# A change to a kernel

A Trainium2 kernel in raw Bass. Each change is traced through the code before it is run; then its result is given, and at the end why.

## The inputs

From the reference program:

~~~python
D_MODEL = 1024
BATCH = 1
SEQ = 256
DEPTH = 2
DEC_BATCH = 8
DEC_SEQ = 8
PAST_LEN = 2048
PAGE_SIZE = 128
A_HEADS = 8
A_HEAD = 64
A_WIDTH = A_HEADS * A_HEAD
LORA_W = 64
LORA_A = 64
LORA_G = 160
SHIFT_W = 3 * A_WIDTH + LORA_W + LORA_A + LORA_G
A_SPLITS = [A_WIDTH, 2 * A_WIDTH, 3 * A_WIDTH, 3 * A_WIDTH + LORA_W, 3 * A_WIDTH + LORA_W + LORA_A]
GN_EPS_A = 64e-5
B_HEADS = 8
B_DK = 64
B_DV = 128
B_QK = B_HEADS * B_DK
B_V = B_HEADS * B_DV
RET_W = 2 * B_QK + 2 * B_V
RET_CHUNK = 128
ROPE_BASE = 10000.0
GN_EPS_B = 1e-5
IN_W = SHIFT_W + RET_W + 2 * D_MODEL
D_FF = -(-8 * D_MODEL // (3 * 256)) * 256
RMS_EPS = 1e-6
kernel_name = 'hybrid_rwkv7_retention_decoder'
_drawn_inputs = setup_inputs
def setup_inputs(seed: int = 0) -> dict:
    key = jax.random.key(seed)
    ks = jax.random.split(key, 32)
    f32 = jnp.float32
    nrm = lambda k, shape, s: jax.random.normal(k, shape, f32) * s
    gain = lambda k, shape: 1.0 + 0.05 * jax.random.normal(k, shape, f32)
    return {
        'x_prompt': nrm(ks[0], (BATCH, SEQ, D_MODEL), 1.0),
        'x_sample': nrm(ks[1], (DEC_BATCH, DEC_SEQ, D_MODEL), 1.0),
        'state_wkv': nrm(ks[2], (DEPTH, DEC_BATCH, A_HEADS, A_HEAD, A_HEAD), 0.1),
        'state_ret': nrm(ks[3], (DEPTH, DEC_BATCH, B_HEADS, B_DK, B_DV), 0.1),
        'state_shift': nrm(ks[4], (DEPTH, DEC_BATCH, SHIFT_W), 1.0),
        'norm_mix_pre': gain(ks[5], (DEPTH, D_MODEL)),
        'w_in': nrm(ks[6], (DEPTH, D_MODEL, IN_W), D_MODEL ** -0.5),
        'mu_shift': jax.random.uniform(ks[7], (DEPTH, SHIFT_W), f32),
        'w0': jax.random.uniform(ks[8], (DEPTH, A_WIDTH), f32, -6.0, 0.0),
        'lora_w_up': nrm(ks[9], (DEPTH, LORA_W, A_WIDTH), 0.5 * LORA_W ** -0.5),
        'a0': nrm(ks[10], (DEPTH, A_WIDTH), 0.3),
        'lora_a_up': nrm(ks[11], (DEPTH, LORA_A, A_WIDTH), 0.5 * LORA_A ** -0.5),
        'lora_g_up': nrm(ks[12], (DEPTH, LORA_G, A_WIDTH), LORA_G ** -0.5),
        'k_k': 0.85 + 0.02 * jax.random.normal(ks[13], (DEPTH, A_WIDTH), f32),
        'k_a': gain(ks[14], (DEPTH, A_WIDTH)),
        'r_k': nrm(ks[15], (DEPTH, A_HEADS, A_HEAD), 0.1),
        'gn_a_gain': gain(ks[16], (DEPTH, A_WIDTH)),
        'gn_a_bias': nrm(ks[17], (DEPTH, A_WIDTH), 0.02),
        'w_out_a': nrm(ks[18], (DEPTH, A_WIDTH, D_MODEL), A_WIDTH ** -0.5),
        'gn_b_gain': gain(ks[19], (DEPTH, B_V)),
        'gn_b_bias': nrm(ks[20], (DEPTH, B_V), 0.02),
        'w_out_b': nrm(ks[21], (DEPTH, B_V, D_MODEL), B_V ** -0.5),
        'w_o': nrm(ks[22], (DEPTH, D_MODEL, D_MODEL), D_MODEL ** -0.5),
        'norm_mix_post': gain(ks[23], (DEPTH, D_MODEL)),
        'norm_ffn_pre': gain(ks[24], (DEPTH, D_MODEL)),
        'w_ffn_gate': nrm(ks[25], (DEPTH, D_MODEL, D_FF), D_MODEL ** -0.5),
        'w_ffn_up': nrm(ks[26], (DEPTH, D_MODEL, D_FF), D_MODEL ** -0.5),
        'w_ffn_down': nrm(ks[27], (DEPTH, D_FF, D_MODEL), D_FF ** -0.5),
        'norm_ffn_post': gain(ks[28], (DEPTH, D_MODEL)),
    }
def setup_inputs(seed=0):
    import zlib
    import numpy as np
    out = dict(_drawn_inputs(seed))
    spreads = {}
    factors = {'gn_a_bias': 3.285, 'gn_b_bias': 2.971}
    for name, (base, spread) in spreads.items():
        noise = np.random.default_rng([zlib.crc32(name.encode()), seed]).standard_normal(out[name].shape)
        drawn = base * np.exp(spread * noise) if base else spread * noise
        out[name] = __import__('jax').numpy.asarray(drawn.astype(out[name].dtype))
    for name, factor in factors.items():
        out[name] = (out[name] * factor).astype(out[name].dtype)
    return out
~~~

## The kernel

This version passes the check below. Parts that the changes do not touch are left out, as marked.

~~~python
import numpy as np
import concourse.bass as bass
from concourse import mybir
from concourse.alu_op_type import AluOpType as ALU
from contextlib import ExitStack
DEPTH, D, KT = 2, 1024, 8
TP, NSEQ, SEQ_S = 256, 8, 8
TS = NSEQ * SEQ_S
T = TP + TS
HP, C = 4, 64
NST = HP + 1
NCHUNK = TP // C
DFF = 2816
FK = DFF // 128
A_W, B_QK, B_V = 512, 512, 1024
# ... lines 16 to 18 left out
T_ZA, T_QK, T_V, T_GATE, T_GAB = 0, 15, 23, 31, 39
# ... lines 20 to 24 left out
X_GROUP_OF = [i for i, (a, b) in enumerate(X_GROUPS) for _ in range(a, b)]
DECAY = float(np.exp(-0.5))
# ... lines 27 to 31 left out
    PV[_n] = (sum(w for _, w in PV.values()), _w)
NPV = sum(w for _, w in PV.values())
# ... lines 34 to 41 stand in the diff
    + [("lora", i) for i in range(4, 8)] + [("za", 9), ("kk", 0)] + [("lora", i) for i in range(8, 12)] \
    + [("za", j) for j in range(10, 13)] + [("sum", 0)] + [("za", 13), ("za", 14)]
SAMPLE = NCHUNK
SEQ = [("w", 0), ("u", 0), ("ys", 0), ("w", 1), ("u", 1), ("ys", 1), ("as0", SAMPLE), ("w", 2), ("as1", SAMPLE), ("u", 2),
       ("as2", SAMPLE), ("ys", 2), ("as3", SAMPLE), ("w", 3), ("w", SAMPLE), ("u", 3), ("u", SAMPLE), ("ys", 3), ("y", SAMPLE),
       ("s0", SAMPLE), ("s1", SAMPLE), ("s2", SAMPLE), ("s3", SAMPLE)]
# ... lines 48 to 51 left out
TAIL_USES = [n for n in TAIL if n[0] not in ("s", "gate")]
SEQ_AT = {n: i + 1 for i, n in enumerate(SEQ)}
EVAC = [q for n in SEQ if n[0] not in ("as0", "as1", "as2") for q in ([("state", n[1]), n] if n[0] == "ys" else [n])]
EVAC_AT = {n: i + 1 for i, n in enumerate(EVAC)}
# ... lines 56 to 58 left out
OPS_AT = {n: i + 1 for i, n in enumerate(OPS)}
def seq_place(name, c):
    if c == SAMPLE:
        return {"w": (3, 0), "u": (3, 256), "y": (2, 0)}[name]
    return {"w": (0, 0), "u": (0, 256), "y": (1, 0), "s": (1, 256)}[name]
FILL = (2, 2, 1)
N_ROUNDS = 5 * NST + HP * 14 + 5
ACT_STEPS, DVE_STEPS = 13, 236
def program(nc, x_t, wts, pvec, lora, shift0, fixed, rmask, trig, rconst, wkv_st, ret_d, ret_t,
            y_t, wkv_p, wkv_s, ret_p, ret_s, shift_o):
    F32, F32R = mybir.dt.float32, mybir.dt.float32r
    ACT = mybir.ActivationFunctionType
    AX = mybir.AxisListType
    ctx = ExitStack()
    with ctx:
# ... lines 74 to 78 left out
        def at(name, kb, cols, dt=F32):
            assert kb * KB + cols * 4 <= 126 * KB
            return nc.alloc_sbuf_tensor_at(name, [128, cols], dt, offset=int(arena_base + kb * KB))
# ... lines 82 to 89 left out
        fx = sb("fx", NFX)
# ... lines 91 to 101 left out
        tok = at("tok", 50, 2560)
# ... lines 103 to 113 left out
        v_f = [at("v_f0", 109, T), at("v_f1", 110.25, T)]
# ... lines 115 to 118 left out
        ret0 = at("ret0", 20, 4096)
        rc_small = at("rc_small", 3.75, NRC - R_DQ)
# ... lines 121 to 133 stand in the diff
        y_out, sq8 = at("y_out", 85, 8 * T), at("sq8", 95, 8 * T)
        tmp1 = at("tmp1", 106, T)
# ... lines 136 to 138 left out
        dense = [ctx.enter_context(nc.psum_tensor(f"dense{i}", [128, 512], F32)) for i in range(3)]
        core = [ctx.enter_context(nc.psum_tensor(f"core{i}", [128, 512], F32)) for i in range(5)]
# ... lines 141 to 149 left out
        def many(n, *names, unit=1):
            return [Signal(name, n, unit) for name in names]
# ... lines 152 to 161 left out
        dve_step, = many(DVE_STEPS, "dve_step")
# ... lines 163 to 168 left out
        rcs_loaded, dmask_loaded = many(1, "rcs_loaded", "dmask_loaded", unit=16)
# ... lines 170 to 177 left out
        zpad_edge, shift_copied, lora_act, cum_ready, exp_ready, kk_sq = many(
            1, "zpad_edge", "shift_copied", "lora_act", "cum_ready", "exp_ready", "kk_sq")
# ... lines 180 to 186 stand in the diff
        kk_root, root_a = many(1, "kk_root", "root_a")
        kk_made, = many(HP, "kk_made")
# ... lines 189 to 193 left out
        seq_done, = many(len(SEQ), "seq_done")
        seq_evac, = many(len(EVAC), "seq_evac")
# ... lines 196 to 202 stand in the diff
        root_b, yb_done = many(HP, "root_b", "yb_done")
        f_ready, silu_ready = many(FK, "f_ready", "silu_ready")
# ... lines 205 to 233 left out
        def ch(t, c, lo=0, hi=T):
            return t[:, c * T + lo:c * T + hi]
        def stream(t, s):
            if s < HP:
                return t[:, s * T:s * T + TP].rearrange("p (m t) -> p m t", m=4)
            return c4(t)[:, :, TP:T]
# ... lines 240 to 245 left out
        def h4(t, w=C):
# ... lines 247 to 252 stand in the diff
        ident, blk, perm, ones = (fx[:, o:o + 128] for o in (F_ID, F_BLK, F_PERM, F_ONES))
        i2 = fx[:, F_I2:F_I2 + C]
# ... lines 255 to 259 left out
        def mask(o):
            return bc(mk[:, o:o + C], 1, 4)
# ... lines 262 to 273 left out
        before = [max([i for i in range(n) if rounds[i][2] == rounds[n][2]], default=-1) for n in range(len(rounds))]
# ... lines 275 to 279 left out
        def _(sp):
# ... lines 281 to 287 left out
            sp.wait_ge(*x_done(DEPTH - 1, len(X_GROUPS)))
# ... lines 289 to 305 left out
        def _(act):
            act.dma_start(fx[:, :], fixed).then_inc(fixed_loaded, 16)
            act.dma_start(pv[:, :].rearrange("p (d n) -> p d n", d=DEPTH), pvec.rearrange("d p n -> p d n")).then_inc(vec_loaded, 16)
# ... lines 309 to 324 left out
            def high_all(upto):
                while made[0] <= min(upto, DEPTH * NT - 1):
# ... lines 327 to 330 left out
                    act.activation(w_hi[n % RING][:, :], w_raw[n % RING][:, :], ACT.Copy).then_inc(hi_ready.sem, 1)
# ... lines 332 to 335 left out
            act.activation(root[:, :], core[0][:, 0:T], ACT.Ln, bias=fx[:, F_EPS:F_EPS + 1], scale=1.0 / D).then_inc(root_log, 1)
            act.wait_ge(root_log, 1)
            act.activation(root[:, :], root[:, :], ACT.Exp, scale=-0.5).then_inc(x_rooted.sem, 1)
            for layer in range(DEPTH):
# ... lines 340 to 359 left out
                for c in range(KT):
                    act.wait_ge(*h_scaled(layer, c + 1))
                    act.activation(ch(h_hi, c), ch(y_out, c), ACT.Copy).then_inc(h_high.sem, 1)
                def za(j):
# ... lines 364 to 367 left out
                    ps = dense[j % 3]
                    act.activation(zpad[:, j * ZW + 1:j * ZW + 1 + TP], ps[:, 0:TP], ACT.Copy)
                    act.activation(zpad[:, j * ZW + 1 + TP:(j + 1) * ZW].rearrange("p (s t) -> p s t", s=NSEQ)[:, :, 1:],
                                        ps[:, TP:T].rearrange("p (s t) -> p s t", s=NSEQ), ACT.Copy).then_inc(dense_evac_a.sem, 1)
                def lora_out(n):
# ... lines 373 to 380 left out
                    ps = core[n % 5][:, 0:T]
# ... lines 382 to 388 left out
                def keys(_):
                    act.wait_ge(*zs_ready(layer, 7))
                    for i in range(HP):
                        act.activation(ch(kk, i), ch(zs, 3 + i), ACT.Copy, scale=vec("k_k", i)).then_inc(kk_made.sem, 1)
# ... lines 393 to 397 left out
                def qk(j):
                    act.wait_ge(*finished(layer, j))
                    high(j + RING)
                    act.activation(ch(qk_raw, j - T_QK), dense[j % 3][:, 0:T], ACT.Copy).then_inc(dense_evac_a.sem, 1)
# ... lines 402 to 415 left out
                for n, (name, lv, s) in enumerate(rounds):
                    if name in ("vt", "tok"):
                        act.wait_ge(*round_done(layer, n + 1))
                        if name == "vt":
                            act.activation(pairs(v_st, s, C), core[s][:, 0:256].rearrange("p (m c) -> p m c", m=4), ACT.Copy).then_inc(evac_s.sem, 1)
                        else:
                            act.activation(pairs(tok, s, 128), core[s][:, :].rearrange("p (m c) -> p m c", m=4), ACT.Copy).then_inc(evac_s.sem, 1)
                act.wait_ge(*round_evac(layer, N_ROUNDS))
                act.dma_start(cos_sin[:, :], trig).then_inc(trig_loaded.sem, 16)
                for i in range(4):
                    to, of = 32 * i, 32 * (i ^ 1)
                    act.dma_start(qk_rot[to:to + 32, :], qk_raw[of:of + 32, :]).then_inc(qk_swapped.sem, 16)
                for j in range(T_V, T_GATE + 1):
                    if j < T_GATE:
                        act.wait_ge(*finished(layer, j))
                        high(j + RING)
                        if j >= T_V + 2:
                            act.wait_ge(*v_turned(layer, j - T_V - 1))
                        act.activation(v_f[j % 2][:, :], dense[j % 3][:, 0:T], ACT.Copy).then_inc(v_feat.sem, 1)
# ... lines 435 to 444 stand in the diff
                act.dma_start(wkv_p[layer], s_st[:, :]).then_inc(wkvp_stored.sem, 16)
                act.wait_ge(*seq_evac(layer, EVAC_AT["y", SAMPLE]))
                act.dma_start(dmask[:, :], rconst[:, 0:R_DQ]).then_inc(dmask_loaded.sem, 16)
# ... lines 448 to 471 left out
                act.dma_start(ret0[:, :], ret_d[layer]).then_inc(ret0_loaded.sem, 16)
                nxt = T_GATE + 4
                gates(nxt - 1, nxt)
                def roots_b(hp):
                    tables(LN_EXP)
                    for par in range(2):
                        act.wait_ge(*var_b(layer, 2 * hp + par + 1))
                        ins = act.activation(ch(sq_b, 2 * hp + par), core[3 + par][:, 0:T], ACT.Ln, bias=eps(2), scale=1.0 / 128)
# ... lines 480 to 482 left out
                    s2 = sq_b[:, 2 * hp * T:(2 * hp + 2) * T]
                    act.activation(s2, s2, ACT.Exp, scale=-0.5).then_inc(root_b.sem, 1)
                for hp in range(HP):
                    for par in range(2):
# ... lines 487 to 492 stand in the diff
                    nxt += sum(FILL)
                    act.wait_ge(*ret_upd_evac(layer, 2 * hp + 2))
                    for par in range(2):
                        act.dma_start(ret_s[layer, 2 * hp + par], ret_tb[par][:, :]).then_inc(rets_stored[par].sem, 16)
                assert nxt == T_WOA
                act.dma_start(ret_p[layer], retp[:, :]).then_inc(retp_stored.sem, 16)
                roots_b(HP - 1)
                for i in range(8):
                    if i % 2 == 0:
                        act.wait_ge(*yb_done(layer, i // 2 + 1))
                    act.activation(ch(h_hi, i), ch(o_b, i), ACT.Copy).then_inc(yb_high.sem, 1)
                    high(T_WOA + 2 + i // 2)
                high(T_WO + 2 - 1)
                def project_out(before, after, group0, gain):
                    for c in range(8):
# ... lines 508 to 511 left out
                        act.activation(ch(y_out, c), bank(g)[:, 0:T], ACT.Copy, scale=vec(gain, c)).then_inc(dense_evac_a.sem, 1)
# ... lines 513 to 517 left out
                for c in range(KT):
                    act.wait_ge(*x_mixed(layer, X_GROUP_OF[c] + 1))
                    act.activation(ch(h_hi, c), ch(x, c), ACT.Copy, scale=vec("ffn_pre", c)).then_inc(h_high.sem, 1)
# ... lines 521 to 540 left out
            for s in (shift_stored, wkvs_stored, wkvp_stored, retp_stored, *rets_stored):
                act.wait_ge(s.sem, DEPTH * s.per_layer * 16)
        @block.vector
        def _(dve):
# ... lines 545 to 553 left out
            for layer in range(DEPTH):
                vec = vec_of(layer)
                steps = [0]
                def link(ins):
                    steps[0] += 1
                    ins.then_inc(dve_step.sem, 1)
                    dve.wait_ge(*dve_step(layer, steps[0]))
# ... lines 561 to 563 left out
                def norm_add(k, added, lows, after=None):
                    for c in range(KT):
                        dve.wait_ge(*y_squared(layer, (k - 1) * KT + c + 1))
                        if c:
                            ins = dve.tensor_tensor(acc[:, :], ch(sq8, 0) if c == 1 else acc[:, :], ch(sq8, c), ALU.add)
# ... lines 569 to 576 left out
                    for i, (lo, hi) in enumerate(X_GROUPS):
# ... lines 578 to 580 left out
                        dve.tensor_tensor(xs, xs, y, ALU.add).then_inc(added.sem, 1)
# ... lines 582 to 604 left out
                dve.tensor_copy(zcols[:, :, 1 + TP::1 + SEQ_S], shift_in[:, :].rearrange("p (c s) -> p c s", c=ZA)).then_inc(zpad_edge.sem, 1)
                dve.wait_ge(*zpad_edge(layer, 1))
                link(dve.tensor_scalar(one_minus_ka[:, :], vec("k_a", 0, HP), -1.0, 1.0, ALU.mult, ALU.add))
                def shifted(j):
# ... lines 609 to 615 left out
                    dve.scalar_tensor_tensor(ch(zs, j, TP, T).rearrange("p (s t) -> p s t", s=NSEQ), seqs(diff), vec("mu", j), seqs(z),
                        ALU.mult, ALU.add).then_inc(zs_ready.sem, 1)
# ... lines 618 to 633 left out
                dve.tensor_copy(shift_out[:, :].rearrange("p (c s) -> p c s", c=ZA), zcols[:, :, TP::1 + SEQ_S]).then_inc(shift_copied.sem, 1)
# ... lines 635 to 649 left out
                def both(out_of, a, b, last=True):
                    for lo, hi, s0, s1 in ((0, TP, 0, HP), (TP, T, HP, NST)):
                        u, v = (t[:, :, lo:hi].rearrange("p h (m c) -> p h m c", c=C) for t in (a, b))
                        ins = dve.tensor_tensor(out_of(s0, s1), u, v, ALU.mult)
# ... lines 654 to 666 left out
                both(in_st(k_st), c4(zk), pn4, last=False).then_inc(k_ready.sem, 1)
# ... lines 668 to 677 left out
                both(in_st(b_st), c4(a_gate), pn4, last=False).then_inc(b_ready.sem, 1)
# ... lines 679 to 720 left out
                def after_step(step):
# ... lines 722 to 740 left out
                    elif name == "y":
                        dve.tensor_tensor(c4(y_a)[:, :, TP:T], pv64("y", c), ar_of(h4(asr, 128), 1), ALU.add).then_inc(seq_evac.sem, 1)
                    elif name in ("s0", "s1", "s2", "s3"):
                        h = int(name[1])
                        st = s0_st[:, h * 512:(h + 1) * 512]
                        link(dve.tensor_tensor(st, st, core[3 + h % 2][:, :], ALU.add))
                        s3 = st.rearrange("p (s c) -> p s c", s=NSEQ)
                        dve.tensor_tensor(s3, s3, bc(seq_decay[:, h * NSEQ:(h + 1) * NSEQ], 2, C), ALU.mult).then_inc(seq_evac.sem, 1)
                    make_after(step)
                def rotate(i):
                    if i == 0:
                        dve.wait_ge(*trig_loaded(layer, 1))
# ... lines 753 to 759 stand in the diff
                        rotate(ROTATE_AFTER.index(step))
                    if step in VALUES_AFTER[1:]:
                        low(layer, T_V + RING + VALUES_AFTER.index(step) - 1)
                    if step == ("u", NCHUNK - 1):
                        low(layer, T_GATE + 2)
                for what, i in TAIL:
                    if what == "s":
                        after_step((f"s{i}", SAMPLE))
                    elif what == "mean":
                        ps = core[TAIL_USES.index((what, i)) % 3][:, 0:T]
                        dve.wait_ge(*mean_a(layer, i + 1))
                        link(dve.scalar_tensor_tensor(ch(y_a, i), ps, -1.0 / C, ch(y_a, i), ALU.mult, ALU.add))
                        dve.tensor_tensor(ch(sq_a, i), ch(y_a, i), ch(y_a, i), ALU.mult).then_inc(cent_a.sem, 1)
# ... lines 773 to 783 stand in the diff
                        y = ch(y_a, i)
                        link(dve.scalar_tensor_tensor(y, y, vec("gna_g", i), ch(sq_a, i), ALU.mult, ALU.mult))
                        link(dve.scalar_tensor_tensor(y, y, vec("gna_b", i), ch(bonus, i), ALU.add, ALU.add))
                        link(dve.tensor_tensor(y, y, ch(g_a, i), ALU.mult))
                        split(ch(ya_hi, i), ch(ya_lo, i), y).then_inc(ya_ready.sem, 1)
                    dve.wait_ge(*ya_ready(layer, HP))
                def finish_yb(hp):
                    dve.wait_ge(*root_b(layer, hp + 1))
                    for i in (2 * hp, 2 * hp + 1):
                        o = ch(o_b, i)
                        link(dve.scalar_tensor_tensor(o, o, vec("gnb_g", i), ch(sq_b, i), ALU.mult, ALU.mult))
                        if i == 0:
                            dve.wait_ge(*evacuated_by(layer, T_GATE + 7))
# ... lines 797 to 816 stand in the diff
                        low(layer, T_GATE + 6)
# ... lines 818 to 820 left out
                    else:
# ... lines 822 to 842 stand in the diff
                        link(dve.scalar_tensor_tensor(ch(o_b, i), core[3 + i % 2][:, 0:T], -1.0 / 128, ch(o_b, i), ALU.mult, ALU.add))
                        dve.tensor_tensor(ch(sq_b, i), ch(o_b, i), ch(o_b, i), ALU.mult).then_inc(cent_b.sem, 1)
# ... lines 845 to 848 left out
                for g in range(G_WOA, G_WOB):
# ... lines 850 to 854 left out
                    if g % 2 == 0:
                        for _ in range(3 if done < 6 else 2):
                            if done < 8:
                                dve.wait_ge(*yb_high(layer, done + 1))
                                dve.tensor_tensor(ch(h_lo, done), ch(o_b, done), ch(h_hi, done).bitcast(F32), ALU.subtract).then_inc(yb_ready.sem, 1)
# ... lines 860 to 904 left out
        def _(pe):
# ... lines 906 to 911 left out
            for layer in range(DEPTH):
                def mm(out, lhsT, rhs, start=True, stop=True):
                    return pe.matmul(out, lhsT, rhs, start=start, stop=stop)
# ... lines 915 to 938 left out
                def norm_sum(k):
                    pe.wait_ge(*squares(layer, k))
                    mm(core[0][:, 0:T], ones, acc[:, :]).then_inc(sum_done.sem, 1)
# ... lines 942 to 963 left out
                def lora_mm(n):
# ... lines 965 to 969 left out
                    ps, c = core[n % 5][:, 0:T], (i % 4) * 128
# ... lines 971 to 978 left out
                for what, i in ZPLAN:
# ... lines 980 to 984 left out
                    elif what == "sum":
                        pe.wait_ge(*kk_sq(layer, 1))
                        pe.wait_ge(*lora_evac(layer, 12))
                        for i in range(HP):
                            mm(core[i][:, 0:T], blk, ch(tmp4, i)).then_inc(kk_sum.sem, 1)
# ... lines 990 to 992 left out
                for i in range(HP):
                    pe.wait_ge(*bonus_in(layer, i + 1))
                    mm(core[i][:, 0:T], blk, ch(bonus, i)).then_inc(bonus_sum.sem, 1)
# ... lines 996 to 1000 left out
                for n, (name, lv, s) in enumerate(rounds):
# ... lines 1002 to 1009 left out
                    for m in range(4):
                        b128 = slice((4 * s + m) * 128, (4 * s + m + 1) * 128)
                        b64 = slice((4 * s + m) * C, (4 * s + m + 1) * C)
                        ps = core[s][:, m * 128:(m + 1) * 128]
# ... lines 1014 to 1032 left out
                v_next = [T_V]
                def v_tile(tile=True):
# ... lines 1035 to 1038 left out
                    if j > T_V:
                        h = j - 1 - T_V
# ... lines 1041 to 1049 stand in the diff
                    pe.wait_ge(*seq_ops(layer, OPS_AT[name, c]))
                def done(ins):
                    ins.then_inc(seq_done.sem, 1)
                pe.wait_ge(*round_evac(layer, N_ROUNDS))
                for name, c in SEQ:
# ... lines 1055 to 1062 left out
                    if name in ("as0", "as1", "as2", "as3"):
# ... lines 1064 to 1068 left out
                        for s in range(NSEQ):
                            toks = slice(s * SEQ_S, (s + 1) * SEQ_S)
# ... lines 1071 to 1109 left out
                def sample_state(h):
                    ops(f"x{h}", SAMPLE)
                    if h == 1:
                        pe.wait_ge(*v_tok_ready(layer, 8))
# ... lines 1114 to 1119 left out
                for what, i in TAIL:
# ... lines 1121 to 1130 left out
                    ps = core[use % 3][:, 0:T]
                    if what == "mean":
                        mm(ps, blk, ch(y_a, i)).then_inc(mean_a.sem, 1)
                    else:
                        pe.wait_ge(*cent_a(layer, i + 1))
                        mm(ps, blk, ch(sq_a, i)).then_inc(var_a.sem, 1)
# ... lines 1137 to 1142 left out
                    return at + n
                def variances(hp):
# ... lines 1145 to 1192 stand in the diff
                    nxt = fill(FILL[2], nxt)
                assert nxt == T_WOA
                pe.wait_ge(*ret_upd_evac(layer, 2 * HP))
# ... lines 1196 to 1231 left out
def constants():
    f = np.float32
    p = np.arange(128)
    head, i = p // C, p % C
# ... lines 1236 to 1248 left out
    def own(m):
# ... lines 1250 to 1259 left out
    t = np.arange(T)
    rm[:, M_RST:] = np.where(t < TP, t % C != 0, (t - TP) % SEQ_S != 0)
    inv = f(10000.0) ** (-np.arange(32, dtype=f) / f(32))
    pos = np.where(t < TP, t, 2048 + (t - TP) % SEQ_S).astype(f)
    ang = (pos[None, :] * inv[(i % 32)][:, None]).astype(f)
    sign = np.where(i < 32, -1, 1)[:, None]
    trig = np.concatenate([np.cos(ang), sign * np.sin(ang)], 1).astype(f)
    rc = np.zeros((128, NRC), np.float64)
    lg = np.log(1.0 - 2.0 ** (-5.0 - np.arange(8)))
    rel = np.arange(TP)[None, :] - p[:, None]
# ... lines 1270 to 1280 stand in the diff
        n = w.shape[2]
        w = np.pad(w, ((0, 0), (0, 0), (0, -n % 128)))
        return w.reshape(DEPTH, KT, 128, -1, 128).transpose(0, 3, 2, 1, 4).reshape(DEPTH, -1, 128, KT * 128)
# ... lines 1284 to 1287 left out
    woa = v["w_out_a"].reshape(DEPTH, 4, 128, 4, 2, 128).transpose(0, 3, 2, 4, 1, 5).reshape(DEPTH, 4, 128, 1024)
    gu = np.stack([tiles(v["w_ffn_gate"]), tiles(v["w_ffn_up"])], 2).reshape(DEPTH, FK // 2, 4, 128, 4, 2, 128)
    gu = gu.transpose(0, 1, 4, 3, 5, 2, 6).reshape(DEPTH, 2 * FK, 128, 1024)
# ... lines 1291 to 1303 left out
    lg = np.pad(v["lora_g_up"], ((0, 0), (0, 96), (0, 0))).reshape(DEPTH, 2, 128, A_W).transpose(0, 2, 1, 3).reshape(DEPTH, 128, -1)
# ... lines 1305 to 1309 left out
    fixed, rm, trig, rc = constants()
    out = dict(
        x_t=x_t, wts=wts, pvec=pvec, lora=lora, shift0=za(v["state_shift"]).reshape(DEPTH, 128, -1),
        fixed=fixed, rmask=rm, trig=trig, rconst=rc,
        wkv_st=s.reshape(DEPTH, 128, -1),
        ret_d=r.reshape(DEPTH, NSEQ, HP, 2, C, 128).transpose(0, 3, 4, 2, 1, 5).reshape(DEPTH, 128, -1),
        ret_t=r.transpose(0, 2, 4, 1, 3).reshape(DEPTH, 8, 128, NSEQ * C),
    )
    return {k: np.ascontiguousarray(q) for k, q in out.items()}
OUTS = dict(y_t=(128, KT * T), wkv_p=(DEPTH, 128, HP * C), wkv_s=(DEPTH, 128, HP * NSEQ * C), ret_p=(DEPTH, 128, 8 * C),
            ret_s=(DEPTH, 8, 128, NSEQ * C), shift_o=(DEPTH, 128, ZA * (NSEQ + 1)))
def unlayout(o):
# ... lines 1322 to 1328 stand in the diff
    sh = np.concatenate([r, k, v, low], 2)
    out = (y[:TP].reshape(1, TP, D), y[TP:].reshape(NSEQ, SEQ_S, D), wkv_p, ret_p, sh[:, :1], wkv_s, ret_s, sh[:, 1:])
    return tuple(np.ascontiguousarray(q) for q in out)
def kernel(**inputs):
    import concourse.bacc as bacc
    from concourse.bass_utils import run_bass_kernel_spmd
    arrays = layout({k: np.asarray(a) for k, a in inputs.items()})
# ... lines 1336 to 1341 left out
~~~

## The check

Each version is built for the chip and then run in the instruction-level simulator with its race detector on. The run must end, and the outputs must be finite and agree with the reference within bounds. A version can fail by a data race, a semaphore race, a deadlock, NaN or inf, wrong values, a read of memory that it has not written, or a refusal by the build. The simulator fills memory that was never written with NaN and refuses most reads of bytes that still belong to an earlier tile.

## Change 1, to the kernel above

~~~diff
--- before.py
+++ after.py
@@ -34,8 +34,7 @@
 F_ID, F_BLK, F_PERM, F_ONES, F_I2, F_BD, F_SEQ, F_EPS, NFX = 0, 128, 256, 384, 512, 576, 578, 586, 589
 M_X1T, M_X1, M_STRT, M_STR, M_INC, M_LT, M_RST = 0, 64, 128, 256, 384, 512, 832
 NMK = M_RST + T
-R_D, R_DS, R_DQ, R_DK, R_KE = 0, 2048, 2560, 3072, 3088
-NRC = R_KE + 64
+R_D, R_DS, R_DQ, R_DK, R_KE, R_QX, NRC = 0, 2048, 2304, 2816, 2832, 2864, 2928
 GAMMA8 = [float((1.0 - 2.0 ** (-5.0 - h)) ** 8) for h in range(8)]
 LORA = (0, 4, 1, 5, 2, 6, 3, 7, 8, 9, 10, 11)
 ZPLAN = [("za", j) for j in range(8)] + [("lora", i) for i in range(4)] + [("za", 8)] \
@@ -121,13 +120,13 @@
         qk_rot = at("qk_rot", 10, 8 * T)
         cos_sin = at("cos_sin", 113.75, 2 * T)
         rot_tmp = at("rot_tmp", 116.25, T)
-        v_tok = at("v_tok", 38, 3072)
+        v_tok = at("v_tok", 38, 2560)
         retp = at("retp", 36, 512)
         s_ga, s_gb, s_gate = at("s_ga", 50, 2560), at("s_gb", 60, 2560), at("s_gate", 80, 2560)
-        kdk, kexp = at("kdk", 90, 256), at("kexp", 91, 1024)
+        kdk, kexp = at("kdk", 90, 256), at("kexp", 91, 512)
         ret_tb = [at("ret_t0", 95, 512), at("ret_t1", 97, 512)]
         dmask = at("dmask", 109, R_DQ)
-        q_bd, st0, st1, sts = at("q_bd", 119, 640), at("st0", 121.5, 512), at("st1", 123.5, 256), at("sts", 124.5, 128)
+        st, sts, q_exp, cross = at("st", 119, 768), at("sts", 122, 128), at("q_exp", 122.5, 256), at("cross", 123.5, 128)
         o_b, sq_b = at("o_b", 70, 2560), at("sq_b", 99, 2560)
         m_hi, m_lo = at("m_hi", 0, 8 * T, F32R), at("m_lo", 10, 8 * T, F32R)
         f_hi, f_lo = at("f_hi", 0, FK * T, F32R), at("f_lo", 27.5, FK * T, F32R)
@@ -180,7 +179,7 @@
         zs_ready, = many(ZA, "zs_ready")
         x_mixed, x_done = many(len(X_GROUPS), "x_mixed", "x_done")
         bonus_in, bonus_out, ya_ready = many(HP, "bonus_in", "bonus_out", "ya_ready")
-        mixed_evac, ret_upd_evac = many(2 * HP, "mixed_evac", "ret_upd_evac")
+        ret_upd_evac, = many(2 * HP, "ret_upd_evac")
         lora_done, lora_evac = many(12, "lora_done", "lora_evac")
         kk_sum, kk_max, bonus_sum, mean_a, cent_a, var_a, log_a = many(
             HP, "kk_sum", "kk_max", "bonus_sum", "mean_a", "cent_a", "var_a", "log_a")
@@ -196,7 +195,10 @@
         v_feat, v_turned, v_tok_ready = many(8, "v_feat", "v_turned", "v_tok_ready")
         act_step, = many(ACT_STEPS, "act_step")
         seq_ops, = many(len(OPS), "seq_ops")
-        qbd_ready, scores, scored, mixed, ret_upd = many(HP, "qbd_ready", "scores", "scored", "mixed", "ret_upd")
+        rotated, = many(8, "rotated")
+        sts_clear, = many(1, "sts_clear")
+        qexp_ready, scores, scored, crossed, mixed, mixed_evac, ret_upd = many(
+            HP, "qexp_ready", "scores", "scored", "crossed", "mixed", "mixed_evac", "ret_upd")
         qk_swapped, = many(4, "qk_swapped", unit=16)
         mean_b, cent_b, var_b, yb_high, yb_ready, m_ready = many(
             8, "mean_b", "cent_b", "var_b", "yb_high", "yb_ready", "m_ready")
@@ -247,6 +249,10 @@
             return t[:, 0:4 * w].rearrange("p (m c) -> p m c", m=4)
         def ar_of(t, i):
             return t.rearrange("p m (a c) -> p m a c", a=2)[:, :, i, :]
+        def v_sample(hp):
+            return v_tok[:, 2048 + hp * 128:2048 + (hp + 1) * 128]
+        def v_block(h, b):
+            return v_tok[:, b * 1024 + h * 128:b * 1024 + (h + 1) * 128]
         def bc(ap, axis, n):
             shape = list(ap.shape)
             return ap.unsqueeze(axis).broadcast_to(shape[:axis] + [n] + shape[axis:])
@@ -435,10 +441,10 @@
                     if j > T_V:
                         h = j - 1 - T_V
                         act.wait_ge(*v_turned(layer, h + 1))
-                        vt = v_tok[:, :].rearrange("p (b c) -> p b c", b=3)
-                        ps = core[4][:, 0:384].rearrange("p (b c) -> p b c", b=3)
-                        act.activation(vt[:, 0:2, h * 128:(h + 1) * 128], ps[:, 0:2, :], ACT.Copy)
-                        act.activation(vt[0:64, 2, h * 128:(h + 1) * 128], ps[0:64, 2, :], ACT.Copy).then_inc(v_tok_ready.sem, 1)
+                        vt = v_tok[:, 0:2048].rearrange("p (b c) -> p b c", b=2)
+                        act.activation(vt[:, :, h * 128:(h + 1) * 128], core[4][:, 0:256].rearrange("p (b c) -> p b c", b=2), ACT.Copy)
+                        own = slice(C * (h % 2), C * (h % 2) + C)
+                        act.activation(v_sample(h // 2)[own], core[4][own, 256:384], ACT.Copy).then_inc(v_tok_ready.sem, 1)
                 act.wait_ge(*seq_evac(layer, EVAC_AT["u", SAMPLE]))
                 act.dma_start(rc_small[:, :], rconst[:, R_DQ:NRC]).then_inc(rcs_loaded.sem, 16)
                 act.wait_ge(*seq_evac(layer, EVAC_AT["state", NCHUNK - 1]))
@@ -487,6 +493,8 @@
                         if hp:
                             act.wait_ge(*rets_stored[par](layer, hp))
                         act.dma_start(ret_tb[par][:, :], ret_t[layer, 2 * hp + par]).then_inc(rett_loaded[par].sem, 16)
+                    act.wait_ge(*scores(layer, hp + 1))
+                    act.activation(cross[:, :], core[2][:, 384:512], ACT.Copy).then_inc(crossed.sem, 1)
                     if hp:
                         roots_b(hp - 1)
                     gates(nxt, nxt + sum(FILL))
@@ -753,7 +761,8 @@
                         dve.wait_ge(*qk_swapped(layer, 4))
                     link(dve.tensor_tensor(ch(qk_rot, i), ch(qk_rot, i), cos_sin[:, T:2 * T], ALU.mult))
                     link(dve.tensor_tensor(rot_tmp[:, :], ch(qk_raw, i), cos_sin[:, 0:T], ALU.mult))
-                    link(dve.tensor_tensor(ch(qk_rot, i), ch(qk_rot, i), rot_tmp[:, :], ALU.add))
+                    dve.tensor_tensor(ch(qk_rot, i), ch(qk_rot, i), rot_tmp[:, :], ALU.add).then_inc(rotated.sem, 1)
+                    dve.wait_ge(*rotated(layer, i + 1))
                 for step in SEQ[:-HP]:
                     after_step(step)
                     if step in ROTATE_AFTER:
@@ -773,11 +782,15 @@
                     if (what, i) in (("mean", 3), ("s", 3)):
                         low(layer, T_GATE + RING + (what == "s"))
                 low(layer, T_GATE + RING + 2)
-                def make_qbd(hp):
-                    q3 = q_bd[:, :].rearrange("p (a t) -> p a t", a=2)
-                    dve.tensor_tensor(q3, bc(ch(qk_rot, hp), 1, 2), bc(fx[:, F_BD:F_BD + 2], 2, T), ALU.mult).then_inc(qbd_ready.sem, 1)
-                    dve.wait_ge(*qbd_ready(layer, hp + 1))
-                make_qbd(0)
+                def make_qexp(hp):
+                    q4 = bc(ch(qk_rot, hp, TP, T).rearrange("p (j t) -> p j t", j=4), 2, 4)
+                    m4 = bc(rc_small[:, R_QX - R_DQ:NRC - R_DQ].rearrange("p (a t) -> p a t", a=4), 1, 4)
+                    dve.tensor_tensor(q_exp[:, :].rearrange("p (j a t) -> p j a t", j=4, a=4), q4, m4, ALU.mult).then_inc(qexp_ready.sem, 1)
+                    dve.wait_ge(*qexp_ready(layer, hp + 1))
+                dve.wait_ge(*rcs_loaded(layer, 1))
+                make_qexp(0)
+                dve.memset(sts[:, :], 0.0).then_inc(sts_clear.sem, 1)
+                dve.wait_ge(*sts_clear(layer, 1))
                 def finish_ya():
                     dve.wait_ge(*root_a(layer, 1))
                     for i in range(HP):
@@ -797,20 +810,27 @@
                         ins = dve.scalar_tensor_tensor(o, o, vec("gnb_b", i), ch(s_gate, i), ALU.add, ALU.mult)
                     ins.then_inc(yb_done.sem, 1)
                 dve.wait_ge(*dmask_loaded(layer, 1))
-                dve.wait_ge(*rcs_loaded(layer, 1))
                 for hp in range(HP):
-                    d3 = dmask[:, 0:2048].rearrange("p (h i) -> p h i", h=8)[:, 2 * hp:2 * hp + 2, :]
                     dve.wait_ge(*scores(layer, hp + 1))
-                    link(dve.tensor_tensor(st0[:, :].rearrange("p (a i) -> p a i", a=2), core[0][:, :].rearrange("p (a i) -> p a i", a=2), d3, ALU.mult))
-                    link(dve.tensor_tensor(st1[:, :].rearrange("p (a i) -> p a i", a=2), core[1][:, 0:256].rearrange("p (a i) -> p a i", a=2),
-                       d3[:, :, 0:128], ALU.mult))
-                    link(dve.tensor_tensor(sts[0:64, :], core[1][0:64, 256:384], dmask[0:64, R_DS + 128 * hp:R_DS + 128 * (hp + 1)], ALU.mult))
+                    for par in range(2):
+                        d = dmask[:, (2 * hp + par) * TP:(2 * hp + par + 1) * TP]
+                        own = slice(C * par, C * par + C)
+                        s2 = st[:, par * 384:(par + 1) * 384]
+                        link(dve.tensor_tensor(s2[:, 0:TP], core[par][:, 0:TP], d, ALU.mult))
+                        link(dve.tensor_tensor(s2[:, TP:384], core[par][:, TP:384], d[:, 0:128], ALU.mult))
+                        link(dve.tensor_tensor(sts[own, par * TS:(par + 1) * TS], core[par][own, 384:448],
+                                               dmask[own, R_DS + TS * hp:R_DS + TS * (hp + 1)], ALU.mult))
                     dk = rc_small[:, R_DK - R_DQ:R_KE - R_DQ].rearrange("p (b h) -> p b h", b=2)[:, :, 2 * hp:2 * hp + 2]
                     link(dve.tensor_tensor(kdk[:, :].rearrange("p (b a d) -> p b a d", b=2, a=2),
                        core[2][:, 0:256].rearrange("p (b a d) -> p b a d", b=2, a=2), bc(dk, 3, C), ALU.mult))
-                    ke = rc_small[0:64, R_KE - R_DQ:].rearrange("p (s h) -> p s h", s=NSEQ)[:, :, 2 * hp:2 * hp + 2]
-                    dve.tensor_tensor(kexp[0:64, :].rearrange("p (s a d) -> p s a d", s=NSEQ, a=2),
-                       bc(core[2][0:64, 256:384].rearrange("p (a d) -> p a d", a=2), 1, NSEQ), bc(ke, 3, C), ALU.mult).then_inc(scored.sem, 1)
+                    for par in range(2):
+                        own = slice(C * par, C * par + C)
+                        ke = rc_small[own, R_KE - R_DQ + NSEQ * hp:R_KE - R_DQ + NSEQ * (hp + 1)]
+                        ins = dve.tensor_tensor(kexp[own, :].rearrange("p (s d) -> p s d", s=NSEQ),
+                                                bc(core[2][own, 256 + C * par:256 + C * (par + 1)], 1, NSEQ), bc(ke, 2, C), ALU.mult)
+                        if par == 0:
+                            link(ins)
+                    ins.then_inc(scored.sem, 1)
                     dve.wait_ge(*scored(layer, hp + 1))
                     fill = T_GATE + 7 + 5 * hp
                     if hp == 0:
@@ -822,21 +842,20 @@
                         finish_yb(hp - 1)
                     low(layer, fill + 1)
                     dve.wait_ge(*mixed(layer, hp + 1))
+                    o2 = o_b[:, 2 * hp * T:(2 * hp + 2) * T].rearrange("p (a t) -> p a t", a=2)
                     for par in range(2):
-                        h = 2 * hp + par
-                        link(dve.tensor_copy(ch(o_b, h, 0, TP), core[3 + par][:, 0:TP]))
-                        link(dve.tensor_tensor(ch(o_b, h, TP, T), core[2][:, par * TS:(par + 1) * TS], rc_small[:, h * TS:(h + 1) * TS], ALU.mult))
-                        dve.tensor_tensor(ch(o_b, h, TP, T), ch(o_b, h, TP, T), core[3 + par][:, TP:T], ALU.add).then_inc(mixed_evac.sem, 1)
-                        dve.wait_ge(*mixed_evac(layer, 2 * hp + par + 1))
+                        link(dve.tensor_copy(o2[:, par, 0:TP], core[3 + par][:, 0:TP]))
+                    dve.tensor_copy(o2[:, :, TP:T], core[3][:, TP:TP + 2 * TS].rearrange("p (a t) -> p a t", a=2)).then_inc(mixed_evac.sem, 1)
+                    dve.wait_ge(*mixed_evac(layer, hp + 1))
                     if hp + 1 < HP:
-                        make_qbd(hp + 1)
+                        make_qexp(hp + 1)
                     low(layer, fill + 2)
                     low(layer, fill + 3)
                     dve.wait_ge(*ret_upd(layer, hp + 1))
-                    link(dve.tensor_copy(retp[:, 128 * hp:128 * (hp + 1)], core[0][:, 0:128]))
+                    link(dve.tensor_copy(retp[:, 128 * hp:128 * (hp + 1)], core[2][:, 0:128]))
                     for par in range(2):
                         dve.wait_ge(*rett_loaded[par](layer, hp + 1))
-                        dve.scalar_tensor_tensor(ret_tb[par][:, :], ret_tb[par][:, :], GAMMA8[2 * hp + par], core[1 + par][:, :], ALU.mult, ALU.add).then_inc(ret_upd_evac.sem, 1)
+                        dve.scalar_tensor_tensor(ret_tb[par][:, :], ret_tb[par][:, :], GAMMA8[2 * hp + par], core[par][:, :], ALU.mult, ALU.add).then_inc(ret_upd_evac.sem, 1)
                         dve.wait_ge(*ret_upd_evac(layer, 2 * hp + par + 1))
                     for i in (2 * hp, 2 * hp + 1):
                         dve.wait_ge(*mean_b(layer, i + 1))
@@ -1041,9 +1060,14 @@
                         pe.wait_ge(*v_feat(layer, h + 1))
                         if h:
                             pe.wait_ge(*v_tok_ready(layer, h))
+                        f = v_f[(h + T_V) % 2]
                         for b in range(2):
-                            pe.transpose(core[4][:, b * 128:(b + 1) * 128], v_f[(h + T_V) % 2][:, b * 128:(b + 1) * 128], ident)
-                        pe.transpose(core[4][0:TS, 256:384], v_f[(h + T_V) % 2][:, TP:T], ident).then_inc(v_turned.sem, 1)
+                            pe.transpose(core[4][:, b * 128:(b + 1) * 128], f[:, b * 128:(b + 1) * 128], ident)
+                        if h % 2:
+                            ins = pe.transpose(core[4][:, 256:384], f[:, TP - TS:T], ident)
+                        else:
+                            ins = pe.transpose(core[4][0:TS, 256:384], f[:, TP:T], ident)
+                        ins.then_inc(v_turned.sem, 1)
                 def evac(name, c):
                     pe.wait_ge(*seq_evac(layer, EVAC_AT[name, c]))
                 def ops(name, c):
@@ -1145,48 +1169,53 @@
                     for par in range(2):
                         pe.wait_ge(*cent_b(layer, 2 * hp + par + 1))
                         mm(core[3 + par][:, 0:T], ones, ch(sq_b, 2 * hp + par)).then_inc(var_b.sem, 1)
+                pe.wait_ge(*rotated(layer, 8))
                 for hp in range(HP):
-                    k = ch(qk_rot, 4 + hp)
-                    q3 = q_bd[:, :].rearrange("p (a t) -> p a t", a=2)
-                    pe.wait_ge(*qbd_ready(layer, hp + 1))
+                    q, k = ch(qk_rot, hp), ch(qk_rot, 4 + hp)
                     if hp:
                         pe.wait_ge(*ret_upd_evac(layer, 2 * hp))
-                    mm(core[0][:, :].rearrange("p (a t) -> p a t", a=2), k[:, 0:128], q3[:, :, 0:TP])
-                    mm(core[1][:, 0:256].rearrange("p (a t) -> p a t", a=2), k[:, 128:TP], q3[:, :, 128:TP])
-                    mm(core[1][0:64, 256:384].rearrange("p (a t) -> p a t", a=2), k[:, TP:T], q3[:, :, TP:T])
+                    halves_of = [slice(C * par, C * par + C) for par in range(2)]
+                    for par, own in enumerate(halves_of):
+                        mm(core[par][:, 0:TP], k[own, 0:128], q[own, 0:TP])
+                    for par, own in enumerate(halves_of):
+                        mm(core[par][:, TP:384], k[own, 128:TP], q[own, 128:TP])
+                    for par, own in enumerate(halves_of):
+                        mm(core[par][own, 384:448], k[own, TP:T], q[own, TP:T])
                     for b in range(2):
                         pe.transpose(core[2][:, b * 128:(b + 1) * 128], k[:, b * 128:(b + 1) * 128], ident)
-                    pe.transpose(core[2][0:64, 256:384], k[:, TP:T], ident).then_inc(scores.sem, 1)
+                    pe.transpose(core[2][:, 256:384], k[:, TP - TS:T], ident)
+                    pe.transpose(core[2][0:TS, 256:384], k[:, TP:T], ident)
+                    pe.wait_ge(*qexp_ready(layer, hp + 1))
+                    if hp == 0:
+                        pe.wait_ge(*ret0_loaded(layer, 1))
+                    for u in range(2):
+                        for j in range(4):
+                            ins = mm(core[2][32 * j:32 * j + 32, 384:512], q_exp[:, (2 * j + u) * 32:(2 * j + u + 1) * 32],
+                                     ret0[:, (hp * NSEQ + 2 * j + u) * 128:(hp * NSEQ + 2 * j + u + 1) * 128], u == 0, u == 1)
+                    ins.then_inc(scores.sem, 1)
                     if hp:
                         variances(hp - 1)
                     nxt = fill(FILL[0], nxt)
                     pe.wait_ge(*scored(layer, hp + 1))
+                    pe.wait_ge(*crossed(layer, hp + 1))
                     if hp:
                         pe.wait_ge(*root_b(layer, hp))
-                    else:
-                        pe.wait_ge(*ret0_loaded(layer, 1))
                     for par in range(2):
-                        h, ps = 2 * hp + par, core[3 + par]
-                        v0, v1, v2 = (v_tok[:, b * 1024 + h * 128:b * 1024 + (h + 1) * 128] for b in range(3))
-                        mm(ps[:, 0:TP], v0, st0[:, par * TP:(par + 1) * TP], True, False)
-                        mm(ps[:, 128:TP], v1, st1[:, par * 128:(par + 1) * 128], False, True)
-                        mm(ps[:, TP:T], v2[0:64, :], sts[0:64, par * TS:(par + 1) * TS])
-                    c3 = core[2][:, 0:128].rearrange("p (a t) -> p a t", a=2)
-                    for s in range(NSEQ):
-                        toks = slice(s * SEQ_S, (s + 1) * SEQ_S)
-                        ins = mm(c3[:, :, toks], ret0[:, (hp * NSEQ + s) * 128:(hp * NSEQ + s + 1) * 128],
-                                 q3[:, :, TP + s * SEQ_S:TP + (s + 1) * SEQ_S])
-                    ins.then_inc(mixed.sem, 1)
+                        h, ps, s2 = 2 * hp + par, core[3 + par], st[:, par * 384:(par + 1) * 384]
+                        mm(ps[:, 0:TP], v_block(h, 0), s2[:, 0:TP], True, False)
+                        mm(ps[:, 128:TP], v_block(h, 1), s2[:, TP:384], False, True)
+                    both = core[3][:, TP:TP + 2 * TS]
+                    mm(both, v_sample(hp), sts[:, :], True, False)
+                    mm(both, cross[:, :], rc_small[:, hp * 128:(hp + 1) * 128], False, True).then_inc(mixed.sem, 1)
                     nxt = fill(FILL[1], nxt)
-                    pe.wait_ge(*mixed_evac(layer, 2 * hp + 2))
+                    pe.wait_ge(*mixed_evac(layer, hp + 1))
+                    for b in range(2):
+                        for par in range(2):
+                            mm(core[2][C * par:C * par + C, 0:128], kdk[:, b * 128 + par * C:b * 128 + (par + 1) * C],
+                               v_block(2 * hp + par, b), b == 0, b == 1)
                     for par in range(2):
-                        h = 2 * hp + par
-                        v0, v1, v2 = (v_tok[:, b * 1024 + h * 128:b * 1024 + (h + 1) * 128] for b in range(3))
-                        ps = core[0][:, par * C:(par + 1) * C]
-                        mm(ps, v0, kdk[:, par * C:(par + 1) * C], True, False)
-                        mm(ps, v1, kdk[:, 128 + par * C:128 + (par + 1) * C], False, True)
-                        ins = mm(core[1 + par][:, :].rearrange("p (s d) -> p s d", s=NSEQ), v2[0:64, :],
-                                 kexp[0:64, :].rearrange("p (s a d) -> p s a d", s=NSEQ, a=2)[:, :, par, :])
+                        own = slice(C * par, C * par + C)
+                        ins = mm(core[par][:, :], v_sample(hp)[own], kexp[own, :])
                     ins.then_inc(ret_upd.sem, 1)
                     for par in range(2):
                         mm(core[3 + par][:, 0:T], ones, ch(o_b, 2 * hp + par)).then_inc(mean_b.sem, 1)
@@ -1270,11 +1299,21 @@
     d = np.where(rel[:, None] >= 0, np.exp(lg[None, :, None] * rel[:, None]), 0) / 8
     rc[:, R_D:R_DS] = d.reshape(128, -1)
     ds = d[:, :, :TS] * seq[:, None, :TS]
-    rc[:, R_DS:R_DQ] = ds.reshape(128, -1)
-    rc[:, R_DQ:R_DK] = np.exp(lg[:, None] * (np.arange(TS) % SEQ_S + 1.0)).reshape(1, -1)
+    for hp in range(HP):
+        for par in range(2):
+            rows, h, o = slice(par * C, par * C + C), 2 * hp + par, R_DS + hp * TS
+            rc[rows, o:o + TS] = ds[:TS, h]
+    dq = np.exp(lg[:, None] * (np.arange(TS) % SEQ_S + 1.0))
+    j, of, tok = p // 32, p % 32 // 16, p // 32 * 16 + p % 16
+    for h in range(8):
+        o = R_DQ + h * TS
+        rc[:, o:o + TS] = dq[h][None, :] * ((of == h % 2)[:, None] & (tok[:, None] == np.arange(TS)[None, :]))
     rc[:, R_DK:R_KE] = (np.exp(lg[None, None] * (TP - 1.0 - (np.arange(2)[None, :, None] * 128 + p[:, None, None]))) / 8).reshape(128, -1)
-    ke = np.exp(lg[None, None] * (SEQ_S - 1.0 - i % SEQ_S)[:, None, None]) / 8 * ((i // SEQ_S)[:, None, None] == np.arange(NSEQ)[None, :, None])
-    rc[:, R_KE:] = ke.reshape(128, -1)
+    own_seq = (i // SEQ_S)[:, None] == np.arange(NSEQ)[None, :]
+    for hp in range(HP):
+        rc[:, R_KE + hp * NSEQ:R_KE + (hp + 1) * NSEQ] = np.exp(lg[2 * hp + head] * (SEQ_S - 1.0 - i % SEQ_S))[:, None] / 8 * own_seq
+    u, par = np.arange(64) // 32, np.arange(64) % 32 // 16
+    rc[:, R_QX:] = (head[:, None] == par[None, :]) & (u[None, :] == np.arange(64)[None, :] % 16 // 8)
     return fixed, rm, trig, rc.astype(f)
 def layout(v):
     def tiles(w):
@@ -1322,7 +1361,7 @@
     y = o["y_t"].reshape(128, KT, T).transpose(2, 1, 0).reshape(T, D)
     wkv_p = o["wkv_p"].reshape(DEPTH, 2, C, HP, C).transpose(0, 3, 1, 4, 2).reshape(DEPTH, 1, 8, C, C)
     wkv_s = o["wkv_s"].reshape(DEPTH, 2, C, HP, NSEQ, C).transpose(0, 4, 3, 1, 5, 2).reshape(DEPTH, NSEQ, 8, C, C)
-    ret_p = o["ret_p"].reshape(DEPTH, 128, 8, C).transpose(0, 2, 3, 1).reshape(DEPTH, 1, 8, C, 128)
+    ret_p = o["ret_p"].reshape(DEPTH, 2, C, HP, 128).transpose(0, 3, 1, 2, 4).reshape(DEPTH, 1, 8, C, 128)
     ret_s = o["ret_s"].reshape(DEPTH, 8, 128, NSEQ, C).transpose(0, 3, 1, 4, 2)
     sh = o["shift_o"].reshape(DEPTH, 128, ZA, NSEQ + 1).transpose(0, 3, 2, 1).reshape(DEPTH, NSEQ + 1, ZA * 128)
     low, k, r, v = sh[:, :, :SHIFT_W - 3 * A_W], sh[:, :, 384:896], sh[:, :, 896:1408], sh[:, :, 1408:]
~~~

### Trace

1. The diff, hunk by hunk.
   - Constants: `R_DQ` 2560→2304, `R_DK` 2816, `R_KE` 2832, `R_QX` 2864, `NRC` 2928.
   - SBUF: `v_tok` 38–48 KiB, `kexp` 91–93, `dmask` 109–118, `st` 119–122, `sts` 122–122.5, `q_exp` 122.5–123.5, `cross` 123.5–124. `rc_small` becomes 624 columns.
   - Semaphores: `mixed_evac` counts `HP`; `rotated`(8), `sts_clear`(1), `qexp_ready` and `crossed` are new.
   - Helpers: `v_sample`, `v_block`.
   - ACT: two-block V copy, sample half by parity, and a `cross` copy out of `core[2]`.
   - DVE: `rotated`, `make_qexp`, memset of `sts`, per-parity masks, one combined sample evacuation.
   - PE: odd-head 128-row V transpose, K=64 scores, 32-row cross products, stacked sample matmul, transposed `retp` product.
   - Host: new `rc` tables and `ret_p` unlayout.

2. Column map. `R_DS`..`R_DQ` holds 4*64=256. `R_DQ`..`R_DK` holds 8*64=512. `R_DK`..`R_KE` holds 16, `R_KE`..`R_QX` holds 4*8=32, and `R_QX`..`NRC` holds 64. `dmask` takes 2304*4=9216 bytes. `rc_small` ends at 3.75 KiB + 2496 bytes = 6.1875 KiB, 128 bytes past the old end of 6.0625. Its upper neighbour is among omitted lines; `qk_rot` at 10 and `ret0` at 20 are clear.

3. Do the new temporaries overlap each other? `st` is 3072 bytes and ends exactly at 122. `sts` is 512, `q_exp` 1024 and `cross` 512, ending at 124, below the old end of 125. `cos_sin` ends at 116.25 and `rot_tmp` at 117.5. No printed allocation overlaps. `q_exp` and `sts` are now written before `dmask_loaded`, earlier than the old `st1` and `sts`; tenants of that range may be omitted. The writes follow the whole DVE tail. Values `finish_ya` reads afterwards could not have lived under the old `st0` either.

4. DVE step count, since `DVE_STEPS` stays 236 and layer 1 targets depend on it. Rotation loses one link in each of 8 calls: −8. Per `hp`, scoring had 3+1=4 links and now has 2*3+1+1=8: +4. Evacuation had 4 and now has 2: −2. Over four trips that is +8, so the net is 0. The suspicion closes numerically.

5. V path. For h=0, `pe.transpose(core[4][0:TS, 256:384], f[:, TP:T], ident)` fills rows 0–63, and ACT copies `own`=0:64 to `v_sample(0)`. For h=1, `f[:, TP - TS:T]` is columns 192:320, so rows 64–127 hold the sample tokens; ACT copies `own`=64:128. For h=7 the same rows go to `v_sample(3)`, columns 2432:2560. Both halves of each block are written before use. The existing wait `v_tok_ready(layer, 8)` closes the PE read.

6. Scores. At hp=0, par=1, `k[64:128, 0:128]` and `q[64:128, 0:256]` give [128,256] in `core[1]`; the next two go to columns 256:384 and 384:448, the last on partitions 64:128. Do different row tiles share a bank? Row tile 0 writes only `core[0]` and row tile 64 only `core[1]`, so the row-tile collision in the Trainium skill's PSUM page does not arise. Each group is one finished matmul, so a later `start` clears bits, not data. `pe.wait_ge(*rotated(layer, 8))` covers the now direct reads of q and k; whether `rotate` runs eight times is in omitted `ROTATE_AFTER`, but there are eight qk tiles.

7. Cross product. `q_exp` column is j*64+a*16+t with a=2u+par, hence (2j+u)*32+par*16+t, which matches the slice. For j=3, u=1, columns 224:256 meet `ret0` sequence 7. The mask `u == t//8` zeroes the other sequence. Output row is 32j+par*16+t.
   Starts for j=0..3 touch four different quadrants of bank `core[2]`, and u=1 adds in each. The PSUM page says zero regions are per quadrant and that different column tiles may share a bank, so no partial sum is lost. Output starts 0/32/64/96 are legal positions.

8. Cross expansion. Host row p has `of = p % 32 // 16` and `tok = p // 32 * 16 + p % 16`, exactly the row order of step 7. `rc_small[:, hp*128:(hp+1)*128]` holds par 0 then par 1, so `cross.T @` it puts decayed values at par*64+t. The extra /8 is absent, as in the former multiply. `v_sample(hp)` times `sts` adds the local part: rows `own`, columns `par*TS`. The off-diagonal blocks come from `dve.memset(sts[:, :], 0.0)`, never overwritten. `ds[:TS, h]` is placed on each half and read by `dmask[own, ...]`.

9. `core[3]` accumulation. The prompt group finishes before `mm(both, ..., True, False)` clears bank bits; the second `both` matmul accumulates on 256:384. DVE copies 0:256 per parity and then both 64-column pieces. `mixed_evac` reaches 1..4 per layer, matching `mixed_evac(layer, hp + 1)`.

10. State update. `scored`, `crossed` and `mixed_evac` precede the PE overwrite of banks 0–2. `kdk[:, b*128+par*64...]` gives rows par*64+d and 128 value columns; the b=0 starts use quadrants 0–1 and 2–3 separately. `unlayout` (2,C,HP,128)→(HP,2,C,128) agrees. For `kexp`, rows 64–127 read `core[2][64:128, 320:384]`; those rows were filled by the `k[:, TP - TS:T]` transpose, and the following 64-row transpose replaces only rows 0–63. `ke` uses the same head and token index.

11. Reuse of `q_exp` and `cross`. DVE makes the next `q_exp` after `mixed`, later than the PE reads. ACT writes the next `cross` after the next `scores`; the TensorE page says matmuls complete in program order, so the earlier read is over. `rcs_loaded` is awaited before `make_qexp(0)`, and `qexp_ready` carries that to PE.

12. Deadlock? ACT now waits for `scores(hp+1)` before `roots_b(hp-1)` and `gates`. At hp=0, scores need `qexp_ready(1)` and `ret0_loaded`, and ACT issued that DMA earlier. At hp=1, scores need `ret_upd_evac(2)`, produced by DVE for the previous trip. Root and variances come after scores. The five fill tiles of the previous trip were served by the previous `gates`. At hp=3 the same holds, so there is no cycle.

13. `core[2]` readers. After `scores`, ACT reads columns 384:512 while DVE may later read 0:384 of the same bank; no wait orders them. The PSUM page warns that two engines reading one bank and quadrant at once collide. DVE first performs six linked operations on `core[0]` and `core[1]`, while ACT copies only 128 columns as soon as it is free. These are reads without a conflicting write, and overlap needs ACT to be late by six operations. It remains a real hazard on the chip, possible rather than certain.

14. Operand shapes: `q4` and the mask are both [128,4,4,16], three free dimensions; PSUM appears once per DVE input pair; matmul partition ranges agree.

15. Weighing: tables, counts and waits close. The main risk is the unordered ACT/DVE read pair on `core[2]`, then the omitted neighbours of `rc_small` and the 122–124 KiB range. The riskiest new access, PE reading `cross`, is closed by `pe.wait_ge(*crossed(layer, hp + 1))`. A pass is forecast, with a bank conflict as the leading alternative.

Verdict before the run: it passes the check (chance of passing: 76 in 100).

### Result

The version failed with a data race.

~~~text
PsumBankConflict: PSUM bank conflict (core 0): DVE READ(core2) and the earlier Activation READ(core2) both use PSUM bank 5, partitions 0-31, and nothing orders them: the earlier instruction is Activation instruction #182 and engine DVE is only synchronized with Activation instructions through #175.
Prior Instruction I-1112 : ACT Activation wait:S[scores]>=1 out=[dt.float32@cross_110_set:[[128, 128], [1, 128]]] in=[dt.float32@core2_set+384:[[512, 128], [1, 128]], 0, 1, 0] func=ActivationFunctionType.Copy  update:S[crossed]++1
Current Instruction I-3263 : DVE TensorTensor wait:S[dve_step]>=84 out=[dt.float32@kdk_102_set:[[256, 128], [1, 256]]] in=[dt.float32@core2_set:[[512, 128], [1, 256]], dt.float32@rc_small_93_set+512:[[624, 128], [8, 2], [1, 2], [0, 64]]] op=AluOpType.mult  update:S[dve_step]++1
~~~

## Trying a fix

Step 13 found it: instruction #182 (I-1112) is ACT's `cross` copy, I-3263 is DVE's `kdk` product, both reading `core2`, bank 5. DVE knows ACT only through #175. Waiting on `crossed` before the `kdk` product orders it and the later `kexp` reads.

~~~diff
--- before.py
+++ after.py
@@ -821,4 +821,5 @@
                         link(dve.tensor_tensor(sts[own, par * TS:(par + 1) * TS], core[par][own, 384:448],
                                                dmask[own, R_DS + TS * hp:R_DS + TS * (hp + 1)], ALU.mult))
+                    dve.wait_ge(*crossed(layer, hp + 1))
                     dk = rc_small[:, R_DK - R_DQ:R_KE - R_DQ].rearrange("p (b h) -> p b h", b=2)[:, :, 2 * hp:2 * hp + 2]
                     link(dve.tensor_tensor(kdk[:, :].rearrange("p (b a d) -> p b a d", b=2, a=2),
~~~

The ACT copy completes before any DVE read of `core[2]` in that trip; `ret_upd_evac` and `scores` already order the reverse direction. The wait adds no `dve_step` count. ACT needs only `scores` and work from earlier trips before `crossed`, so no cycle appears. What may still surface is a later fault that the first message hid, in the matmuls, the numbers or an unprinted neighbour; a pass is likely. Chance of passing: 86 in 100.

The patched version passed the check.

The run confirms that ordering DVE behind ACT's copy clears the conflict, and that no other fault stops this check; the patched version was not run on a chip. It cures the fault. It gives up the overlap of the `cross` copy with the `kdk` product, and from the second trip DVE also stands behind ACT's wait on `rets_stored`. The forecast's "no cycle" rests partly on left-out ACT lines; the run shows no deadlock.

## Why change 1 failed

The deciding rule is on the Trainium skill's PSUM page and is enforced by the check: two engines on one bank and quadrant must be ordered, reads against reads and disjoint columns included. Before the change, the printed retention loop had DVE as the sole reader of `core[2]`, so there were no reads by two engines to order. A chip would be exposed too: the page measured ScalarE-read with VectorE-read collisions raising error 1004 and mostly giving wrong data.

The trace in hindsight. Step 13 had the pair and then talked itself out of it. "These are reads without a conflicting write" is no defence, because the page it cites includes reads against reads. "Overlap needs ACT to be late by six operations" treats a head start as an order. Those six links only serialize DVE with itself.

ACT can well be late in later trips: before its copy it waits on `rets_stored[par](layer, hp)`, the completion of the previous stores.

Step 15 repeated the error by ranking a pass above the hazard. Its `pe.wait_ge(*crossed(layer, hp + 1))` does close PE's read of `cross`, but that read was not the riskiest access: the line does not hold DVE back from `core[2]`. Searching the printed DVE loop for a wait on `crossed` before the `kdk` multiply would have shown none. The link count in step 4, net 0, stands: the patched version adds a wait but no link, and passes with `DVE_STEPS` at 236.

To carry over. When a change gives a second engine a read of a PSUM bank and quadrant that another engine already reads, look for a chain of waits, direct or through a third engine, that orders the two reads; disjoint columns, read-only access and a head start of several instructions do not order them.
